# A change to a kernel

A Trainium2 kernel in raw Bass. Each change is traced through the code before it is run; then its result is given, and at the end why.

## The inputs

From the reference program:

~~~python
D_MODEL = 1024
BATCH = 1
SEQ = 1024
DEPTH = 1
GRID_W = 64
CTX_LEN = 256
N_MOD = 6
DIFF_HEADS = 4
DIFF_DH = 64
DIFF_VD = 2 * DIFF_DH
ATTN_WIDTH = DIFF_HEADS * DIFF_VD
HY_WIDTH = D_MODEL - ATTN_WIDTH
HY_ORDER = 2
HY_DIRS = 2
HY_EMB_DIM = 33
HY_BANDS = (HY_EMB_DIM - 1) // 2
HY_FILTER_ORDER = 64
HY_DECAY_TARGET = 1e-2
HY_FAST_DECAY_PCT = 0.3
HY_SLOW_DECAY_PCT = 1.5
Q_COLS = DIFF_HEADS * 2 * DIFF_DH
K_COLS = Q_COLS
V_COLS = ATTN_WIDTH
HY_COLS = (HY_ORDER + 1) * HY_WIDTH
IN_COLS = Q_COLS + K_COLS + V_COLS + HY_COLS
MIX_WIDTH = ATTN_WIDTH + HY_WIDTH
D_FF = 2816
SHORT_CONV = 3
ROPE_BASE = 10000.0
QBLOCK = 128
EPS = 1e-6
F32 = jnp.float32
CHUNK = 64
LEFT_CHUNKS = 8
HEAD_DIM = 64
N_HEADS_A = 8
N_HEADS_B = 8
WIDTH_A = N_HEADS_A * HEAD_DIM
WIDTH_B = N_HEADS_B * HEAD_DIM
MAX_REL = 128
N_REL = 2 * MAX_REL + 1
QUERY_BLOCK = 128
CONV_WIDTH = 3
IN_WIDTH = 3 * WIDTH_A + 3 * WIDTH_B + 2 * D_MODEL
_drawn_inputs = setup_inputs
def setup_inputs(seed=0):
    out = dict(first_inputs(seed))
    for name, value in second_inputs(seed + 1).items():
        if name != "x":
            out[name + "_2"] = value
    return out
def setup_inputs(seed=0):
    import zlib
    import numpy as np
    out = dict(_drawn_inputs(seed))
    spreads = {}
    factors = {'b_mod': 3.11,
     'norm_mix': 8.0,
     'norm_ffn': 8.0,
     'lam_q1': 8.0,
     'lam_k1': 8.0,
     'lam_q2': 5.138,
     'lam_k2': 22.221,
     'subln': 8.0,
     'hy_conv_b': 5.324,
     'hy_freq': 8.0,
     'hy_norm': 8.0,
     'ffn_conv_b': 8.0,
     'norm1_g_2': 5.795,
     'q_norm_g_2': 8.0,
     'k_norm_g_2': 8.0,
     'rel_bias_2': 6.343,
     'norm2_g_2': 3.804,
     'ffn_conv_b_2': 7.855}
    for name, (base, spread) in spreads.items():
        noise = np.random.default_rng([zlib.crc32(name.encode()), seed]).standard_normal(out[name].shape)
        drawn = base * np.exp(spread * noise) if base else spread * noise
        out[name] = __import__('jax').numpy.asarray(drawn.astype(out[name].dtype))
    for name, factor in factors.items():
        out[name] = (out[name] * factor).astype(out[name].dtype)
    return out
~~~

## The kernel

This version passes the check below. Parts that the changes do not touch are left out, as marked.

~~~python
from contextlib import ExitStack
import math
import numpy as np
import concourse.bass as bass
from concourse import mybir
F32 = mybir.dt.float32
F32R = mybir.dt.float32r
ALU = mybir.AluOpType
ACT = mybir.ActivationFunctionType
AX = mybir.AxisListType
S, D, C = 1024, 1024, 256
DFF = 2816
# ... lines 13 to 16 left out
EPS = 1e-6
# ... lines 18 to 24 left out
SOFF = {}
_o = 0
for _n, _c in SMALL:
    SOFF[_n] = _o
    _o += _c
NSMALL = _o
# ... lines 31 to 38 left out
    for _ in range(2):
# ... lines 40 to 60 left out
    for _ in range(2):
        out += [("dfwd", i) for i in range(8)] + [("dinv", i) for i in range(8)]
    out += [("wout", i) for i in range(8)]
    def ffn(up, down):
        h = NF // 2
        for fh in range(2):
            for f in range(fh * h, fh * h + h):
                out.append((up, f))
                out.append((up, NF + f))
            for _ in range(2):
                out.extend((down, f) for f in range(fh * h, fh * h + h))
# ... lines 72 to 79 left out
def _build(nc, A, OUT, ctx):
    def sem(name):
        return ctx.enter_context(nc.semaphore(name))
    class Queue:
        def __init__(self, name, engine):
            self.e, self.sem, self.n, self.seen = engine, sem("s_" + name), 0, {}
            self.k = 0
        def wait(self, *toks):
# ... lines 88 to 91 left out
        def __call__(self, f, *toks, sig=True):
            self.wait(*toks)
# ... lines 94 to 99 left out
        def here(self):
            return (self.sem, self.n)
# ... lines 102 to 114 left out
    def dma(eng, key, dst, src, *toks):
        if key not in dma_s:
            dma_s[key], dma_n[key] = sem("d_" + key), 0
        if dma_n[key]:
            eng.wait((dma_s[key], dma_n[key]))
        eng.wait(*toks)
        dma_n[key] += 16
        eng.e.dma_start(dst, src).then_inc(dma_s[key], 16)
        return (dma_s[key], dma_n[key])
    def fence():
        PH.append((pe.k,act.k,dve.k))
        toks = [q.here() for q in (pe, act, dve, pool) if q.n] + [(dma_s[k], dma_n[k]) for k in dma_s if not k.startswith("raw")]
        for q in (act, dve, pool):
            q.wait(*toks)
    def sbx(stack, name, shape, dt=F32):
        return stack.enter_context(nc.sbuf_tensor(name, shape, dt))
    H = sbx(ctx, "H", [128, 2, 8, 1024], F32R)
    HL = sbx(ctx, "HL", [128, NH, 2, 1024], F32R)
    RAW = sbx(ctx, "RAW", [128, NR, 1024])
    small = sbx(ctx, "small", [128, NSMALL])
    ident = sbx(ctx, "ident", [128, 128])
    ones = sbx(ctx, "ones", [128, 128])
    modx = sbx(ctx, "modx", [128, 48])
    modc = sbx(ctx, "modc", [128, 16])
    gsc = sbx(ctx, "gsc", [128, 40])
    lamb = sbx(ctx, "lamb", [128, 8])
    PS = ctx.enter_context(nc.psum_tensor("PS", [128, 8, 512], F32))
    def scr(name, shape):
        return nc.dram_tensor(name, shape, F32, kind="Internal").ap()
# ... lines 144 to 148 left out
    d_x = scr("scr_x", [8, 128, 1024])
# ... lines 150 to 152 left out
    def sm(name, i=0, p=128):
        return small[0:p, SOFF[name] + i:SOFF[name] + i + 1]
    t_small = [dma(sp, "c0", small[:, :], A["small"][:, :]), dma(sp, "c1", ident[:, :], A["ident"][:, :])]
    t_ones = dve(lambda e: e.memset(ones[:, :], 1.0))
    sched = schedule()
    class Stream:
# ... lines 159 to 165 left out
        def pump(self):
            while self.nd < len(sched) and (self.nd < NR or self.raw_free[self.nd - NR] is not None):
                j = self.nd
                name, k = sched[j]
                src = A["w_" + name][k]
                self.load[j] = dma(sp, f"raw{j % NR}", RAW[:, j % NR, :], src, self.raw_free[j - NR] if j >= NR else None)
                self.nd += 1
            while self.ns < len(sched) and self.ns <= self.i + LA and self.ns < self.nd:
# ... lines 174 to 182 left out
                t1 = act(lambda e, r=r, h=h: e.activation(h[:, 0, :], r, ACT.Copy), self.load[j], w)
                t2 = dve(lambda e, r=r, h=h: e.tensor_tensor(h[:, 1, :], r, h[:, 0, :].bitcast(F32), ALU.subtract),
# ... lines 185 to 204 left out
        def done(self, tok):
# ... lines 206 to 208 left out
            else:
                self.hl_free.append([tok])
            self.i += 1
            self.pump()
    W = Stream()
    def mm(out, l, r, start, stop, toks=(), sig=False, grp=False):
        pe.k += (l.dtype == F32)
        return pe(lambda e: e.matmul(out, l, r, start=start, stop=stop, skip_group_check=grp), toks, sig=sig)
    def tr(out, x, toks=(), sig=False):
        return pe(lambda e: e.transpose(out, x, ident[:, :]), toks, sig=sig)
    bank = [None] * 8
    def mm3(out, lh, ll, rh, rl, first, last, toks=(), sig=False):
        mm(out, lh, rh, first, False, toks)
        mm(out, lh, rl, False, False)
        return mm(out, ll, rh, False, last, sig=sig)
    pair = [0]
    npair = [4]
    def next_pair():
# ... lines 227 to 240 stand in the diff
    def Hl(k, h):
        return H[:, 1, k, h * 512:(h + 1) * 512]
    def two(b):
        return PS[:, b:b + 2, :].rearrange("p a n -> p (a n)")
    def split_to(hi, lo, src, toks, free=None):
        t1 = act(lambda e: e.activation(hi, src, ACT.Copy), toks, free)
        t2 = dve(lambda e: e.tensor_tensor(lo, src, hi.bitcast(F32), ALU.subtract), toks, free, t1)
        return [t1, t2]
# ... lines 249 to 251 left out
    cc = small[:, SOFF["c"]:SOFF["c"] + 16]
    t1 = act(lambda e: e.activation(sg[:, :], cc, ACT.Silu), t_small)
    tcs = [dve(lambda e, i=i: e.tensor_copy(csl[:, :, i], sg[:, 8 * i:8 * i + 8]), t1) for i in range(2)]
    tl = [dve(lambda e, i=i: e.tensor_tensor(lt[:, i:i + 1], sm(f"lam_q{i + 1}", 0, 64), sm(f"lam_k{i + 1}", 0, 64), ALU.mult), t_small) for i in range(2)]
    t = mm(PS[:, 6, 0:2], ones[0:64, :], lt[:, :], True, True, [tl, t_ones, bank[6]], sig=True)
    t = act(lambda e: e.activation(lamb[:, 0:2], PS[:, 6, 0:2], ACT.Exp), t)
    bank[6] = t
    t = dve(lambda e: e.tensor_tensor(lamb[:, 2:3], lamb[:, 1:2], lamb[:, 0:1], ALU.subtract), t)
    t_lam = dve(lambda e: e.tensor_scalar(lamb[:, 3:4], lamb[:, 2:3], LAM_INIT, None, ALU.subtract), t)
    t_sub = dve(lambda e: e.tensor_scalar(lamb[:, 4:5], sm("subln"), 1.0 - LAM_INIT, None, ALU.mult), t_small)
    def mod_unit(j):
        u, ut = W.take("wmod", j)
        for k in range(8):
            t = mm(PS[:, 7, 2 * j:2 * j + 2], u[:, k * 128:(k + 1) * 128], csl[:, k, :], k == 0, k == 7,
# ... lines 266 to 281 stand in the diff
    Rc = sbx(xs_, "Rc", [128, 256])
    npair[0] = 3
    with ExitStack() as g:
        w4 = sbx(g, "w4", [64, 2048])
        dl = sbx(g, "dl", [128, 2048])
        zf = sbx(g, "zf", [33, 1024])
        w1 = sbx(g, "w1", [33, 64])
        w23 = sbx(g, "w23", [64, 128])
# ... lines 290 to 298 left out
        tc = [dma(sp, "c2", w4[:, :], A["hy_w4"][:, :]), dma(sp, "c3", dl[:, :], A["deltas"][:, :]),
              dma(sp, "c4", zf[:, :], A["zf"][:, :]), dma(sp, "c5", w1[:, :], A["hy_w1"][:, :]),
              dma(sp, "c6", w23[:, 0:64], A["hy_w2"][:, :]), dma(sp, "c7", w23[:, 64:128], A["hy_w3"][:, :]),
              dma(sp, "c8", fcol[:, :], A["fcol"][:, :])]
        W.pump()
        txc = dma(sp, "xc", xc, A["ctxT"].rearrange("k p n -> p k n"))
        txl = [dma(sp, f"x{i}", X[:, i, :], A["xT"][i]) for i in range(8)]
        for j in range(2):
            mod_unit(j)
        sums = {}
# ... lines 309 to 329 left out
        for layer in range(3):
# ... lines 331 to 336 left out
            a0, a1, a2 = ha[0], ha[1], ha[2 + layer % 2]
# ... lines 338 to 347 left out
            ct = act(lambda e, a2=a2: e.activation(a2[:, :], a0[:, :], ACT.Sin), t)
            cur = a2
        t_h3 = ct
        t_sq = [sums[1024], sums[256]]
# ... lines 352 to 355 left out
        for o in range(2):
            t_H = []
            for mt in range(8):
                b = next_pair()
                s = mt % 2
                tw = act(lambda e, s=s, o=o, mt=mt: e.activation(win[:, s, :], dl[:, o * 1024:(o + 1) * 1024], ACT.Exp,
                                                                scale=fcol[:, mt:mt + 1]), tc, t_hw[s])
                for c in range(2):
                    tm = mm(PS[:, b + c, :], h3[:, mt * 128:(mt + 1) * 128], w4[:, (2 * o + c) * 512:(2 * o + c + 1) * 512],
                            True, True, [t_h3, tc, bank[b + c]], sig=True)
                th = dve(lambda e, b=b, s=s: e.tensor_tensor(hw[:, s, :], two(b), win[:, s, :], ALU.mult), tm, tw, t_eo[s])
                bank[b] = bank[b + 1] = th
                t_hw[s] = th
                te = dve(lambda e, s=s, mt=mt: e.scalar_tensor_tensor(eo[:, s, 0:512], hw[:, s, 512:1024], fcol[:, 8 + mt:9 + mt],
                                                                    hw[:, s, 0:512], ALU.mult, ALU.add), th, t_H[mt - 2] if mt >= 2 else None, t_used)
                tp = pool(lambda e, s=s: e.tensor_tensor(eo[:, s, 512:1024], hw[:, s, 0:512], hw[:, s, 512:1024], ALU.subtract),
                          th, t_H[mt - 2] if mt >= 2 else None, t_used)
# ... lines 373 to 380 stand in the diff
                    b = next_pair()
                    off = part * 512
                    for par in range(2):
                        for k in range(4):
                            kk = 4 * par + k
                            w = slice(kk * 128, (kk + 1) * 128)
                            t = mm3(PS[:, b + par, :], u[:, 0, w], u[:, 1, w], H[:, 0, kk, off:off + 512], H[:, 1, kk, off:off + 512],
                                    k == 0, k == 3, [ut, t_H[kk], bank[b + par]], sig=(k == 3))
# ... lines 389 to 394 left out
                    tk = act(lambda e, s=s, b=b: e.activation(ks[:, s, :], PS[:, b + 1, :], ACT.Copy), t)
                    bank[b + 1] = tk
                    x1 = dve(lambda e, s=s, b=b, ti=ti: e.tensor_tensor(ko[:, ti, 0:512], PS[:, b, :], ks[:, s, :], ALU.add), t, tk, t_ko[ti])
                    x2 = dve(lambda e, s=s, b=b, ti=ti: e.tensor_tensor(ko[:, ti + 1, 0:512], PS[:, b, :], ks[:, s, :], ALU.subtract), t, tk, t_ko[ti + 1])
                    bank[b] = x2
                    act.wait(x2)
                    t_ko[ti] = dma(pool, f"ko{ti}", d_K[8 * o + ft][:, off:off + 512], ko[:, ti, 0:512], x1)
                    t_ko[ti + 1] = dma(pool, f"ko{ti + 1}", d_K[8 * o + 4 + ft][:, off:off + 512], ko[:, ti + 1, 0:512], x2)
            t_used = pe.here()
        fence()
    t = t_last
    b0 = SOFF["b_mod"]
# ... lines 407 to 412 stand in the diff
    t_gc = dve(lambda e: e.scalar_tensor_tensor(gsc[:, 8:16], modc[:, 8:16], 1.0, nm, ALU.add, ALU.mult), tc_)
    t_mod = [t_gx, t_gc, tx, tc_]
    heads = ctx.enter_context(ExitStack())
    q_ = sbx(heads, "q1", [128, 2, 2, 1024])
    k_ = sbx(heads, "k1", [128, 2, 1280])
    v_ = sbx(heads, "v1", [128, 2, 10, 128])
    free_head = [None, None]
    tld = {}
    def load_head(h, *toks):
        s = h % 2
        w = [free_head[s], toks]
        tld[h] = [dma(pool, f"hq{s}", q_[0:64, s, 0, :], d_q[h][0:64], w), dma(pool, f"hr{s}", q_[64:128, s, 1, :], d_q[h][64:128], w),
                  dma(pool, f"hk{s}", k_[:, s, :], d_k[h], w),
                  dma(pool, f"hv{s}", v_[:, s], d_v[:, :, h * 128:(h + 1) * 128].rearrange("t p n -> p t n"), w), t_qz]
    with ExitStack() as g:
# ... lines 428 to 431 left out
        txc = dma(sp, "xc", xc, A["ctxT"].rearrange("k p n -> p k n"), act.here(), dve.here(), pool.here(), pe.here(), t_ko)
        trp = [dma(sp, "c9", rope[:, :, :], A["rope"][:, :, :]), dma(sp, "c10", perm[:, :], A["perm"][:, :])]
        def norm_in(src, toks, R, width, gcol, shcol, Hd, hfree):
            xs, gs, sh = ([f(i) for i in range(8)] for f in (src, gcol, shcol))
            out = []
            for i in range(8):
                x, g_, h_, hi, lo = xs[i], gs[i], sh[i], Hd(0, i), Hd(1, i)
                t = dve(lambda e: e.scalar_tensor_tensor(x, x, g_, R[:, 0:width], ALU.mult, ALU.mult), toks[i], t_rx, t_rc, t_mod)
                t1 = act(lambda e: e.activation(hi, x, ACT.Identity, bias=h_), t, hfree)
                t2 = dve(lambda e: e.scalar_tensor_tensor(lo, x, h_, hi.bitcast(F32), ALU.add, ALU.subtract), t1, hfree)
# ... lines 442 to 460 left out
        def values(hsrc_h, hsrc_l, htok, ntile, name, first, dst, more):
            for u_ in range(4):
                u, ut = W.take(name, first + u_)
                for i in range(ntile):
                    for k in range(2):
                        kt = 2 * u_ + k
# ... lines 467 to 492 left out
        def rope_job(b, tg, dst):
            s, s2 = evs(), evs()
            traw = act(lambda e: e.activation(ev[:, s, :], two(b), ACT.Copy), tg, evf[s])
            bank[b] = bank[b + 1] = traw
            def later():
                tt = None
                tp = pool(lambda e: e.tensor_tensor(ev[:, s2, :], ev[:, s, :], rope[:, 0, :], ALU.mult), traw, evf[s2], trp)
                for h in range(2):
                    sl = slice(h * 512, (h + 1) * 512)
# ... lines 502 to 509 left out
        for n in range(8):
            u, ut = W.take("wqkv", n)
            b, tg = gemm_unit(u, ut, Hh, Hl, t_Hx)
# ... lines 513 to 553 left out
        t_mod2 = dve(lambda e: e.scalar_tensor_tensor(gsc[:, 16:24], modx[:, 32:40], 1.0, small[:, nf:nf + 8], ALU.add, ALU.mult), t)
# ... lines 555 to 561 left out
    with ExitStack() as g:
        E = sbx(g, "E1", [128, 2, 2, 1280])
# ... lines 564 to 672 left out
    with ExitStack() as g:
        QR = sbx(g, "QR", [128, 2, 8, 1024], F32R)
        z = sbx(g, "z", [128, 4, 1024])
        kt_ = sbx(g, "kt", [128, 2, 1024])
        tp_ = sbx(g, "tp", [128, 2, 1024])
        t_z = [dma(sp, f"z{c}", z[:, c, :], d_hy[c], act.here(), dve.here(), pool.here(), pe.here(), t_ao, [(dma_s[k], dma_n[k]) for k in ("ev0", "ev1", "ev2", "ev3", "ev4", "ev5")]) for c in range(4)]
        tpf, ktf = [None, None], [None, None]
        t_PM = None
        for o in range(2):
            for c in range(4):
                s = c % 2
                x1 = dve(lambda e, s=s, c=c: e.tensor_tensor(tp_[:, s, 0:512], z[:, c, 0:512], z[:, c, 1023:511:-1], ALU.add), t_z[c], tpf[s])
                x2 = dve(lambda e, s=s, c=c: e.tensor_tensor(tp_[:, s, 512:1024], z[:, c, 0:512], z[:, c, 1023:511:-1], ALU.subtract), t_z[c], tpf[s])
# ... lines 686 to 689 left out
            for st_ in range(4):
                for pm in range(2):
                    b = 4 * pm + st_
                    sl = slice(pm * 512, (pm + 1) * 512)
                    t1 = act(lambda e, b=b, sl=sl, st_=st_: e.activation(H[:, 0, 4 + st_, sl], PS[:, b, :], ACT.Copy), tm, t_PM)
                    t2 = dve(lambda e, b=b, sl=sl, st_=st_: e.tensor_tensor(H[:, 1, 4 + st_, sl], PS[:, b, :], H[:, 0, 4 + st_, sl].bitcast(F32), ALU.subtract), t1, t_PM)
# ... lines 696 to 698 left out
            for ft in range(8):
                s = ft % 2
                tk = dma(pool, f"kt{s}", kt_[:, s, :], d_K[8 * o + ft], ktf[s])
                u, ut = W.take("dfwd", ft)
                b = 2 * (ft % 2)
                for pm in range(2):
                    for k in range(4):
                        w = slice(pm * 512 + k * 128, pm * 512 + (k + 1) * 128)
                        sl = slice(pm * 512, (pm + 1) * 512)
# ... lines 708 to 710 left out
                U, V = PS[:, b, :], PS[:, b + 1, :]
                Kr, Ki = kt_[:, s, 0:512], kt_[:, s, 512:1024]
                a, c_ = tp_[:, s, 0:512], tp_[:, s, 512:1024]
                x1 = dve(lambda e, a=a, U=U, Kr=Kr: e.tensor_tensor(a, U, Kr, ALU.mult), t, tk, tpf[s])
                x2 = dve(lambda e, c_=c_, V=V, Kr=Kr: e.tensor_tensor(c_, V, Kr, ALU.mult), t, tk, tpf[s])
# ... lines 716 to 724 left out
            for ft in range(8):
                u, ut = W.take("dinv", ft)
                for c in range(4):
                    for pm in range(2):
                        cs = slice(pm * 512 + c * 128, pm * 512 + (c + 1) * 128)
                        ts = slice(pm * 512, (pm + 1) * 512)
                        t = mm3(PS[:, 2 * c + pm, :], QR[:, 0, ft, cs], QR[:, 1, ft, cs], u[:, 0, ts], u[:, 1, ts], ft == 0, ft == 7,
                                [ut, t_QR[ft], bank[2 * c + pm]], sig=(ft == 7 or (c == 3 and pm == 1)))
# ... lines 733 to 736 left out
            for c in range(4):
                s = c % 2
                tk = dma(pool, f"kt{s}", kt_[:, s, :], d_hy[4 + 4 * o + c], ktf[s])
                a, b_ = PS[:, 2 * c, :], PS[:, 2 * c + 1, :]
                sk = small[:, SOFF["hy_skip"] + 4 * o + c:SOFF["hy_skip"] + 4 * o + c + 1]
                z1, z2 = z[:, c, 0:512], z[:, c, 1023:511:-1]
                x1 = dve(lambda e, z1=z1, a=a, sk=sk: e.scalar_tensor_tensor(z1, z1, sk, a, ALU.mult, ALU.add), t_z[c])
                x2 = dve(lambda e, z2=z2, a=a, sk=sk: e.scalar_tensor_tensor(z2, z2, sk, a, ALU.mult, ALU.add), t_z[c])
                x3 = dve(lambda e, z1=z1, b_=b_: e.tensor_tensor(z1, z1, b_, ALU.add), x1)
                x4 = dve(lambda e, z2=z2, b_=b_: e.tensor_tensor(z2, z2, b_, ALU.subtract), x2)
                bank[2 * c] = bank[2 * c + 1] = x4
                x5 = dve(lambda e, c=c, s=s: e.tensor_tensor(z[:, c, :], z[:, c, :], kt_[:, s, :], ALU.mult), x3, x4, tk)
                ktf[s] = x5
                t_z[c] = x5
        ta = None
        for c in range(4):
            if c == 0:
                ta = act(lambda e: e.activation(tp_[:, 0, :], z[:, 0, :], ACT.Square), t_z[0], tpf)
# ... lines 755 to 761 stand in the diff
            x = dve(lambda e, c=c, gn=gn: e.scalar_tensor_tensor(z[:, c, :], z[:, c, :], gn, kt_[:, 0, :], ALU.mult, ALU.mult), tr_)
            t_hy.append(split_to(H[:, 0, 4 + c, :], H[:, 1, 4 + c, :], z[:, c, :], x, t_PM))
        t_H = [t_ao[2 * i:2 * i + 2] for i in range(4)] + t_hy
        fence()
    def out_proj(g, X, acc, tmp, xsrc, gate, units, t_H, key):
        ta = None
        tx = []
        fr = [None, None]
        fq = [None, None]
        t_in = {}
        for n in range(8):
            s = n % 2
            t_in[n] = dma(pool, f"{key}{s}", tmp[:, s, :], xsrc[n], fr[s])
# ... lines 775 to 780 stand in the diff
            else:
                x = dve(lambda e, n=n, s=s, p=p: e.tensor_tensor(X[:, n, :], p, tmp[:, s, :], ALU.add), tg, t_in[n])
            bank[b] = bank[b + 1] = x
            if n == 0:
                ta = act(lambda e: e.activation(acc[:, :], X[:, 0, :], ACT.Square), x)
            else:
                y = act(lambda e, n=n, s=s: e.activation(tmp[:, s, :], X[:, n, :], ACT.Square), x)
# ... lines 788 to 809 stand in the diff
        cv = sbx(g, "cv" + up, [128, 2, 1024])
        hs = sbx(g, "hs" + up, [128, 3, 2, 512], F32R)
        cvf = [None, None]
        hsf = [None] * 3
# ... lines 814 to 826 stand in the diff
                def conv(o, p, col, tg, free, second=second):
                    sfx = "_2" if second else ""
                    nc_ = 2 * NF if second else NF
                    cwo, cbo = SOFF["ffn_conv_w" + sfx], SOFF["ffn_conv_b" + sfx]
                    w = [small[:, cwo + nc_ * q + col:cwo + nc_ * q + col + 1] for q in range(3)]
                    bb = small[:, cbo + col:cbo + col + 1]
                    if second:
                        t = act(lambda e: e.activation(o, p, ACT.Identity, bias=bb, scale=w[2]), tg, free)
                        t = dve(lambda e: e.scalar_tensor_tensor(o[:, 1:1024], p[:, 0:1023], w[1], o[:, 1:1024], ALU.mult, ALU.add), t)
                        return dve(lambda e: e.scalar_tensor_tensor(o[:, 2:1024], p[:, 0:1022], w[0], o[:, 2:1024], ALU.mult, ALU.add), t)
                    t = act(lambda e: e.activation(o, p, ACT.Identity, bias=bb, scale=w[1]), tg, free)
                    t = dve(lambda e: e.scalar_tensor_tensor(o[:, 1:1024], p[:, 0:1023], w[0], o[:, 1:1024], ALU.mult, ALU.add), t)
                    return dve(lambda e: e.scalar_tensor_tensor(o[:, 0:1023], p[:, 1:1024], w[2], o[:, 0:1023], ALU.mult, ALU.add), t)
# ... lines 840 to 846 stand in the diff
                if second:
                    tb = conv(cv[:, cs, :], pb, NF + f, tg, cvf[cs])
                    bank[b] = bank[b + 1] = tb
                    t_hid[i] = dve(lambda e, i=i, cs=cs: e.tensor_tensor(hid[:, i, :], hid[:, i, :], cv[:, cs, :], ALU.mult), tb, tga)
                    cvf[cs] = t_hid[i]
                else:
                    t_hid[i] = dve(lambda e, i=i, pb=pb: e.tensor_tensor(hid[:, i, :], pb, hid[:, i, :], ALU.mult), tg, tga)
                    bank[b] = bank[b + 1] = t_hid[i]
            def hsplit(hf, i):
# ... lines 856 to 858 left out
                r = split_to(hs[:, s, 0, :], hs[:, s, 1, :], hid[:, i, hf * 512:(hf + 1) * 512], t_hid[i], hsf[s])
                return s, r
            seq = [(hf, i) for hf in range(2) for i in range(nh)]
            pend = [hsplit(*seq[0]), hsplit(*seq[1])]
            for n, (hf, i) in enumerate(seq):
                s, r = pend.pop(0)
                u, ut = W.take(down, fh * nh + i)
                for dt_ in range(8):
                    w = slice(dt_ * 128, (dt_ + 1) * 128)
                    t = mm3(PS[:, dt_, :], u[:, 0, w], u[:, 1, w], hs[:, s, 0, :], hs[:, s, 1, :], i == 0, i == nh - 1,
                            [ut, r, bank[dt_]], sig=(i == nh - 1 or dt_ == 7))
                    if i == nh - 1:
                        sl = slice(hf * 512, (hf + 1) * 512)
                        if dt_ == 0:
                            hids = []
                        hids.append(t)
                W.done(t)
                hsf[s] = t
                if n + 2 < len(seq):
                    pend.append(hsplit(*seq[n + 2]))
                if i == nh - 1:
                    for dt_ in range(8):
                        xs = X[:, dt_, sl]
                        if gate is not None:
                            x = dve(lambda e, xs=xs, dt_=dt_: e.scalar_tensor_tensor(xs, PS[:, dt_, :], gate(dt_), xs, ALU.mult, ALU.add), hids[dt_])
# ... lines 884 to 902 stand in the diff
        with ExitStack() as g2:
# ... lines 904 to 934 stand in the diff
    k_ = sbx(heads, "k2", [128, 2, 1024])
    v_ = sbx(heads, "v2", [128, 2, 8, 128])
    t_qz = [dve(lambda e: e.memset(q_[64:128, :, 0, :], 0.0)), dve(lambda e: e.memset(q_[0:64, :, 1, :], 0.0))]
    pair_free = [None, None]
    tld = {}
    def load_pair(n, *toks):
        br, p, s = n // 4, n % 4, n % 2
        w = [pair_free[s], toks]
        tld[n] = [dma(pool, f"hq{s}", q_[0:64, s, 0, :], d_qk2[8 * br + p][0:64], w),
                  dma(pool, f"hr{s}", q_[64:128, s, 1, :], d_qk2[8 * br + p][64:128], w),
                  dma(pool, f"hk{s}", k_[:, s, :], d_qk2[8 * br + 4 + p], w),
                  dma(pool, f"hv{s}", v_[:, s], d_v2[br][:, :, p * 128:(p + 1) * 128].rearrange("t p n -> p t n"), w), t_qz]
    with ExitStack() as g:
# ... lines 948 to 950 left out
        t_bo = dma(sp, "c11", bones[:, :], A["bones"][:, :], act.here(), dve.here(), pe.here())
# ... lines 952 to 960 left out
        def qknorm(b, tg, dst, gain):
            s, s2 = evs(), evs()
            traw = act(lambda e: e.activation(ev[:, s, :], two(b), ACT.Copy), tg, evf[s])
            bank[b] = bank[b + 1] = traw
            tq = pool(lambda e: e.tensor_tensor(ev[:, s2, :], ev[:, s, :], ev[:, s, :], ALU.mult), traw, evf[s2])
            r = rkn[0] % 2
            rkn[0] += 1
            def later():
                for h in range(2):
                    sl = slice(h * 512, (h + 1) * 512)
                    t = mm(PS[:, 6 + h, :], bones[:, :], ev[:, s2, sl], True, True, [tq, t_bo, bank[6 + h]], sig=True)
                t = dve(lambda e: e.tensor_scalar(Rk[:, r, :], two(6), 1.0 / 64, EPS, ALU.mult, ALU.add), t, rkf[r])
                bank[6] = bank[7] = t
                evf[s2] = t
                t = act(lambda e: e.activation(Rk[:, r, :], Rk[:, r, :], ACT.Sqrt), t)
                t = dve(lambda e: e.reciprocal(Rk[:, r, :], Rk[:, r, :]), t)
                t = dve(lambda e: e.scalar_tensor_tensor(ev[:, s, :], ev[:, s, :], gain, Rk[:, r, :], ALU.mult, ALU.mult), t)
                rkf[r] = t
                evf[s] = dma(pool, f"ew{s}", dst, ev[:, s, :], t)
            return later
        for vs in range(2):
            for u_ in range(4):
                u, ut = W.take("proj2", 32 + 4 * vs + u_)
                for i in range(8):
                    for k in range(2):
# ... lines 986 to 992 stand in the diff
                if i % 2:
                    te = act(lambda e, s=s, i=i: e.activation(ev[:, s, 0:512], PS[:, i, :], ACT.Copy), t, evf[s])
                else:
                    te = dve(lambda e, s=s, i=i: e.tensor_copy(ev[:, s, 0:512], PS[:, i, :]), t, evf[s])
                bank[i] = te
                evf[s] = dma(pool, f"ew{s}", d_v2[vs][i], ev[:, s, 0:512], te)
# ... lines 999 to 1005 stand in the diff
            later = qknorm(b, tg, d_qk2[n], sm("q_norm_g_2") if n < 4 else sm("k_norm_g_2"))
# ... lines 1007 to 1013 stand in the diff
            bank[b] = bank[b + 1] = t
            evf[s] = dma(pool, f"ew{s}", d_qk2[n], ev[:, s, :], t)
        stored = [(dma_s[k], dma_n[k]) for k in dma_s if k[:2] == "ew"]
        load_pair(0, stored)
# ... lines 1018 to 1024 stand in the diff
            bank[b] = bank[b + 1] = t
            evf[s] = dma(pool, f"ew{s}", d_g[n - 16], ev[:, s, :], t)
        npair[0] = 4
        fence()
    with ExitStack() as g:
        B = sbx(g, "B2", [128, 8, 640])
        NS = 5
        E = sbx(g, "E2", [128, NS, 1025])
# ... lines 1033 to 1036 left out
        tB = dma(pool, "c12", B[:, :, :], A["bias2"].rearrange("h p n -> p h n"))
        tB = [tB, pool(lambda e: e.memset(B[0:64, :, 576:640], -1e30), tB)]
        tB.append(pool(lambda e: e.memset(B[64:128, :, 0:64], -1e30), tB))
        t_one = dve(lambda e: e.memset(E[:, :, 1024:1025], 1.0))
        t_H = [[], []]
# ... lines 1042 to 1046 left out
        def span(br, t):
            lo = max(0, t - 4) if br == 0 else 0
            return lo, (t + 1 - lo) * 128
        def scores(j):
            br, h, t = jobs[j]
            s = j % NS
            lo, n = span(br, t)
# ... lines 1054 to 1069 left out
        def exponents(j):
# ... lines 1071 to 1079 left out
            x1 = act(lambda e: e.activation(keep, p, ACT.Sigmoid, scale=-0.125), tm, slot_E[s])
            x2 = act(lambda e: e.activation(take, p, ACT.Sigmoid, scale=0.125), tm, slot_E[s], bias_read[0])
            bank[b] = bank[b + 1] = x2
            dk, dt_ = keep[:, n - 128:n], take[:, n - 128:n]
            y1 = pool(lambda e: e.affine_select(out=dk, in_=dk, compare_op=ALU.is_gt, fill=1.0, base=0, pattern=[[-1, 128]], channel_multiplier=1), x1)
            y2 = pool(lambda e: e.affine_select(out=dt_, in_=dt_, compare_op=ALU.is_gt, fill=0.0, base=0, pattern=[[-1, 128]], channel_multiplier=1), x2)
# ... lines 1086 to 1097 left out
        def turn(j):
            br, h, t = jobs[j]
            s, i = j % NS, t % 4
            lo, n = span(br, t)
            src = E[:, s, :] if br == 0 else Sc[:, s, :]
            for c in range(0, n // 128, 4):
# ... lines 1104 to 1108 left out
                ps = PS[:, b, 0:m * 128].rearrange("p (k n) -> p k n", k=m)
# ... lines 1110 to 1117 left out
        def values_of(j):
# ... lines 1119 to 1138 left out
            hi = H[:, 0, 4 * br + p, gr * 512:(gr + 1) * 512]
            lo_ = H[:, 1, 4 * br + p, gr * 512:(gr + 1) * 512]
            t1 = act(lambda e: e.activation(hi, PS[:, ob, :], ACT.Copy), tm)
            t2 = dve(lambda e: e.tensor_tensor(lo_, PS[:, ob, :], hi.bitcast(F32), ALU.subtract), t1)
# ... lines 1143 to 1166 left out
    with ExitStack() as g:
# ... lines 1168 to 1171 left out
        for n in range(8):
            s = 2 * (n % 2)
            l1 = dma(pool, f"g{s}", gt[:, s, :], d_g[n], gf[s])
            l2 = dma(pool, f"g{s + 1}", gt[:, s + 1, :], d_g[8 + n], gf[s + 1])
            u, ut = W.take("br", n)
            ba, ta_ = gemm_unit(u, ut, lambda k, h: Hh(k, h), lambda k, h: Hl(k, h), [t_H[0]] * 8, nk=4)
            bb, tb_ = gemm_unit(u, ut, lambda k, h: Hh(4 + k, h), lambda k, h: Hl(4 + k, h), [t_H[1]] * 8, nk=4, koff=4)
            W.done(tb_)
            x1 = dve(lambda e, n=n, s=s, ba=ba: e.tensor_tensor(mixed[:, n, :], two(ba), gt[:, s, :], ALU.mult), ta_, l1)
            bank[ba] = bank[ba + 1] = x1
            x2 = dve(lambda e, s=s, bb=bb: e.tensor_tensor(gt[:, s + 1, :], two(bb), gt[:, s + 1, :], ALU.mult), tb_, l2)
            bank[bb] = bank[bb + 1] = x2
            x3 = pool(lambda e, n=n, s=s: e.tensor_tensor(mixed[:, n, :], mixed[:, n, :], gt[:, s + 1, :], ALU.add), x1, x2)
            gf[s], gf[s + 1] = x1, x3
            tmx.append(x3)
        hfree = pe.here()
        t_H = [split_to(H[:, 0, i, :], H[:, 1, i, :], mixed[:, i, :], tmx[i], hfree) for i in range(8)]
        fence()
    with ExitStack() as g:
        X = sbx(g, "X2", [128, 8, 1024])
        acc = sbx(g, "acc2", [128, 1024])
        with ExitStack() as g2:
# ... lines 1194 to 1204 stand in the diff
    f64, f32 = np.float64, np.float32
    K = {}
    K["ident"] = np.eye(128, dtype=f32)
    b = np.zeros((128, 128), f32)
    b[:64, :64] = 1
    b[64:, 64:] = 1
    K["bones"] = b
    inv = (f32(10000.0) ** (-np.arange(16, dtype=f32) / f32(16))).astype(f32)
# ... lines 1213 to 1242 left out
    fr = np.arange(512)
# ... lines 1244 to 1309 left out
def kernel(**inputs):
# ... lines 1311 to 1315 left out
    for n, a in arrays.items():
        A[n] = nc.dram_tensor(f"in_{n}", a.shape, mybir.dt.from_np(a.dtype), kind="ExternalInput").ap()
        feed[f"in_{n}"] = a
    OUT = nc.dram_tensor("out_0", (8, 128, 1024), F32, kind="ExternalOutput").ap()
# ... lines 1320 to 1324 left out
~~~

## The check

Each version is built for the chip and then run in the instruction-level simulator with its race detector on. The run must end, and the outputs must be finite and agree with the reference within bounds. A version can fail by a data race, a semaphore race, a deadlock, NaN or inf, wrong values, a read of memory that it has not written, or a refusal by the build. The simulator fills memory that was never written with NaN and refuses most reads of bytes that still belong to an earlier tile.

## Change 1, to the kernel above

~~~diff
--- before.py
+++ after.py
@@ -227,14 +227,14 @@
         p = pair[0] % npair[0]
         pair[0] += 1
         return 2 * p
-    def gemm_unit(unit, utok, rhs_h, rhs_l, rtok, nk=8, halves=2, width=512, koff=0):
+    def gemm_unit(unit, utok, rhs_h, rhs_l, rtok, nk=8, halves=2, width=512, koff=0, byhalf=False):
         b = next_pair()
         for h in range(halves):
             o = PS[:, b + h, 0:width]
             for k in range(nk):
                 w = slice((koff + k) * 128, (koff + k + 1) * 128)
                 t = mm3(o, unit[:, 0, w], unit[:, 1, w], rhs_h(k, h), rhs_l(k, h), k == 0, k == nk - 1,
-                        [utok, rtok[k], bank[b + h]], sig=(k == nk - 1))
+                        [utok, rtok[k][h] if byhalf else rtok[k], bank[b + h]], sig=(k == nk - 1))
         return b, t
     def Hh(k, h):
         return H[:, 0, k, h * 512:(h + 1) * 512]
@@ -266,16 +266,18 @@
                    [ut, tcs, bank[7]], sig=(k == 7))
         W.done(t)
         return t
-    def stat(R, b, acc, toks, n, width=1024, scale=1.0 / 1024):
-        t = None
-        for h in range(0, width, 512):
-            w = min(512, width - h)
-            t = mm(PS[:, b + h // 512, 0:w], ones[:, :], acc[:, h:h + w], True, True, [toks, t_ones, bank[b + h // 512]], sig=True)
-        src = two(b)[:, 0:width]
-        t = dve(lambda e: e.tensor_scalar(R[:, 0:width], src, scale, EPS, ALU.mult, ALU.add), t)
-        bank[b] = bank[b + 1] = t
-        t = act(lambda e: e.activation(R[:, 0:width], R[:, 0:width], ACT.Sqrt), t)
-        return dve(lambda e: e.reciprocal(R[:, 0:width], R[:, 0:width]), t)
+    def stat(R, b, acc, toks, width=1024, scale=1.0 / 1024):
+        out = []
+        for h in range((width + 511) // 512):
+            w = min(512, width)
+            r = R[:, h * 512:h * 512 + w]
+            t = mm(PS[:, b + h, 0:w], ones[:, :], acc[:, h * 512:h * 512 + w], True, True,
+                   [toks[h] if isinstance(toks, list) else toks, t_ones, bank[b + h]], sig=True)
+            t = dve(lambda e: e.tensor_scalar(r, PS[:, b + h, 0:w], scale, EPS, ALU.mult, ALU.add), t)
+            bank[b + h] = t
+            t = act(lambda e: e.activation(r, r, ACT.Sqrt), t)
+            out.append(dve(lambda e: e.reciprocal(r, r), t))
+        return out
     xs_ = ctx.enter_context(ExitStack())
     X = sbx(xs_, "Xp", [128, 8, 1024])
     Rx = sbx(xs_, "Rx", [128, 1024])
@@ -373,8 +375,8 @@
                 t_eo[s] = [te, tp]
                 t_H.append(split_to(H[:, 0, mt, :], H[:, 1, mt, :], eo[:, s, :], [te, tp], t_used))
             if o == 0:
-                t_rx = stat(Rx, next_pair(), Rx, sums[1024], 8)
-                t_rc = stat(Rc, next_pair(), Rc, sums[256], 8, 256)
+                t_rx = stat(Rx, next_pair(), Rx, sums[1024])
+                t_rc = stat(Rc, next_pair(), Rc, sums[256], 256)
             for part in range(2):
                 for ft in range(4):
                     u, ut = W.take(("fcos", "fsin")[part], ft)
@@ -407,6 +409,7 @@
     mv = PS[:, 7, 0:96].rearrange("p (j c) -> p c j", c=2)
     tx = dve(lambda e: e.tensor_tensor(modx[:, 0:16], mv[:, 0, 0:16], small[:, b0:b0 + 16], ALU.add), t, t_small)
     tc_ = dve(lambda e: e.tensor_tensor(modc[:, 0:16], mv[:, 1, 0:16], small[:, b0:b0 + 16], ALU.add), t, t_small)
+    bank[7] = [tx, tc_]
     n0 = SOFF["norm_mix"]
     nm = small[:, n0:n0 + 8]
     t_gx = dve(lambda e: e.scalar_tensor_tensor(gsc[:, 0:8], modx[:, 8:16], 1.0, nm, ALU.add, ALU.mult), tx)
@@ -755,7 +758,7 @@
             else:
                 t = act(lambda e, c=c: e.activation(tp_[:, 1, :], z[:, c, :], ACT.Square), t_z[c], tpf, ta)
                 ta = dve(lambda e: e.tensor_tensor(tp_[:, 0, :], tp_[:, 0, :], tp_[:, 1, :], ALU.add), t, ta)
-        tr_ = stat(kt_[:, 0, :], 0, tp_[:, 0, :], [ta, ktf], 4, 1024, 1.0 / 512)
+        tr_ = stat(kt_[:, 0, :], 0, tp_[:, 0, :], [[ta, ktf]] * 2, 1024, 1.0 / 512)
         t_hy = []
         for c in range(4):
             gn = sm("hy_norm", c)
@@ -775,6 +778,23 @@
             u, ut = W.take(units, n)
             b, tg = gemm_unit(u, ut, Hh, Hl, t_H)
             W.done(tg)
+            if n == 7:
+                tl = []
+                for h in range(2):
+                    sl = slice(h * 512, (h + 1) * 512)
+                    xs, ps, ts, ac = X[:, 7, sl], PS[:, b + h, :], tmp[:, s, sl], acc[:, sl]
+                    if gate is not None:
+                        x = dve(lambda e: e.scalar_tensor_tensor(xs, ps, gate(7), ts, ALU.mult, ALU.add), tg, t_in[n])
+                    else:
+                        x = dve(lambda e: e.tensor_tensor(xs, ps, ts, ALU.add), tg, t_in[n])
+                    bank[b + h] = x
+                    y = act(lambda e: e.activation(ts, xs, ACT.Square), x)
+                    tl.append(y)
+                for h in range(2):
+                    sl = slice(h * 512, (h + 1) * 512)
+                    ts, ac = tmp[:, s, sl], acc[:, sl]
+                    tl[h] = dve(lambda e: e.tensor_tensor(ac, ac, ts, ALU.add), tl[h], ta)
+                return tx, tl
             p = two(b)
             if gate is not None:
                 x = dve(lambda e, n=n, s=s, p=p: e.scalar_tensor_tensor(X[:, n, :], p, gate(n), tmp[:, s, :], ALU.mult, ALU.add), tg, t_in[n])
@@ -788,22 +808,27 @@
                 ta = dve(lambda e, s=s: e.tensor_tensor(acc[:, :], acc[:, :], tmp[:, s, :], ALU.add), y, ta)
             fr[s] = ta
             tx.append(x)
-        return tx, ta
-    def to_H(X, R, tr_, tmp, gcol, shcol, hfree, toks=None):
+    def to_H(X, R, tr_, tmp, gcol, shcol, hfree, toks=None, h0=0, h1=2, ntmp=4):
         out = []
-        fr = [None, None]
-        for i in range(8):
-            s = i % 2
-            t = dve(lambda e, i=i, s=s: e.scalar_tensor_tensor(tmp[:, s, :], X[:, i, :], gcol(i), R[:, :], ALU.mult, ALU.mult), tr_, fr[s], toks)
-            if shcol is None:
-                t1 = act(lambda e, i=i, s=s: e.activation(H[:, 0, i, :], tmp[:, s, :], ACT.Copy), t, hfree)
-                t2 = dve(lambda e, i=i, s=s: e.tensor_tensor(H[:, 1, i, :], tmp[:, s, :], H[:, 0, i, :].bitcast(F32), ALU.subtract), t1, hfree)
-            else:
-                t1 = act(lambda e, i=i, s=s: e.activation(H[:, 0, i, :], tmp[:, s, :], ACT.Identity, bias=shcol(i)), t, hfree)
-                t2 = dve(lambda e, i=i, s=s: e.scalar_tensor_tensor(H[:, 1, i, :], tmp[:, s, :], shcol(i), H[:, 0, i, :].bitcast(F32), ALU.add, ALU.subtract), t1, hfree)
-            fr[s] = [t1, t2]
-            out.append([t1, t2])
+        for h in range(h0, h1):
+            sl = slice(h * 512, (h + 1) * 512)
+            for i in range(8):
+                q = to_n[0] % ntmp
+                to_n[0] += 1
+                x, r, o, hi, lo, g_ = X[:, i, sl], R[:, sl], tmp(q), H[:, 0, i, sl], H[:, 1, i, sl], gcol(i)
+                eng = pool if i % 3 == 2 and shcol is None else dve
+                t = dve(lambda e: e.scalar_tensor_tensor(o, x, g_, r, ALU.mult, ALU.mult), tr_[h], to_free.get(q), toks)
+                if shcol is None:
+                    t1 = act(lambda e: e.activation(hi, o, ACT.Copy), t, hfree)
+                    t2 = eng(lambda e: e.tensor_tensor(lo, o, hi.bitcast(F32), ALU.subtract), t1, t, hfree)
+                else:
+                    s_ = shcol(i)
+                    t1 = act(lambda e: e.activation(hi, o, ACT.Identity, bias=s_), t, hfree)
+                    t2 = dve(lambda e: e.scalar_tensor_tensor(lo, o, s_, hi.bitcast(F32), ALU.add, ALU.subtract), t1, hfree)
+                to_free[q] = [t1, t2]
+                out.append([t1, t2])
         return out
+    to_n, to_free = [0], {}
     def ffn(g, X, t_H, up, down, second, gate, acc, last):
         nh = NF // 2
         hid = sbx(g, "hid" + up, [128, nh, 1024])
@@ -814,13 +839,14 @@
         hn = 0
         t_hid = [None] * nh
         hid_free = None
-        ta = None
+        sqf = hidf = None
+        ta = []
         tx = []
         for fh in range(2):
             for i in range(nh):
                 f = fh * nh + i
                 u, ut = W.take(up, f)
-                b, tg = gemm_unit(u, ut, Hh, Hl, t_H)
+                b, tg = gemm_unit(u, ut, Hh, Hl, t_H, byhalf=True)
                 W.done(tg)
                 pa = two(b)
                 cs = i % 2
@@ -840,7 +866,7 @@
                 tcv = conv(hid[:, i, :], pa, f, tg, hid_free)
                 bank[b] = bank[b + 1] = tcv
                 u, ut = W.take(up, NF + f)
-                b, tg = gemm_unit(u, ut, Hh, Hl, t_H)
+                b, tg = gemm_unit(u, ut, Hh, Hl, t_H, byhalf=True)
                 W.done(tg)
                 pb = two(b)
                 tga = act(lambda e, i=i: e.activation(hid[:, i, :], hid[:, i, :], ACT.Silu if second else ACT.Gelu), tcv)
@@ -884,19 +910,28 @@
                         else:
                             x = dve(lambda e, xs=xs, dt_=dt_: e.tensor_tensor(xs, PS[:, dt_, :], xs, ALU.add), hids[dt_])
                         bank[dt_] = x
+                        tx.append(x)
                         if fh == 1 and last:
-                            tx.append(dma(pool, f"out{dt_}{hf}", OUT[dt_][:, sl], xs, x))
-                        elif fh == 1:
-                            if dt_ == 0:
-                                ta = act(lambda e, xs=xs, sl=sl: e.activation(acc[:, sl], xs, ACT.Square), x)
-                            else:
-                                c2 = dt_ % 2
-                                y = act(lambda e, xs=xs, c2=c2: e.activation(cv[:, c2, 0:512], xs, ACT.Square), x, cvf[c2])
-                                ta = dve(lambda e, sl=sl, c2=c2: e.tensor_tensor(acc[:, sl], acc[:, sl], cv[:, c2, 0:512], ALU.add), y, ta)
-                                cvf[c2] = ta
-                            tx.append(x)
+                            tx[-1] = dma(pool, f"out{dt_}{hf}", OUT[dt_][:, sl], xs, x)
+                    if fh == 1 and not last:
+                        s1, s2 = acc[:, sl], cv[:, hf, 512:1024]
+                        for dt_ in range(8):
+                            xs, x, g_ = X[:, dt_, sl], tx[-8 + dt_], sm("final_norm", dt_)
+                            a1 = s1 if dt_ == 0 else cv[:, 0, 0:512]
+                            a2 = s2 if dt_ == 0 else cv[:, 1, 0:512]
+                            if dt_ and hf:
+                                a1, a2 = hid[:, dt_, 0:512], hid[:, dt_, 512:1024]
+                            w = [dve.here(), sqf]
+                            y2 = act(lambda e: e.activation(a2, xs, ACT.Square, scale=g_), x, w if dt_ == 0 or hf == 0 else None)
+                            y1 = pool(lambda e: e.tensor_tensor(a1, xs, xs, ALU.mult), x, w if dt_ == 0 or hf == 0 else None, hidf)
+                            if dt_:
+                                y2 = dve(lambda e: e.tensor_tensor(s2, s2, a2, ALU.add), y2)
+                                y1 = pool(lambda e: e.tensor_tensor(s1, s1, a1, ALU.add), y1)
+                            sqf = [y1, y2]
+                        ta.append([y1, y2])
+                        hidf = None
             hid_free = [dve.here(), act.here()]
-        return tx, ta
+        return tx, ta, hid, cv, hid_free
     with ExitStack() as g:
         X = sbx(g, "X1", [128, 8, 1024])
         acc = sbx(g, "acc1", [128, 1024])
@@ -904,31 +939,39 @@
             tmp = sbx(g2, "tmp1", [128, 2, 1024])
             R = sbx(g2, "R1", [128, 1024])
             tx, ta = out_proj(g2, X, acc, tmp, A["xT"], lambda n: modx[:, 16 + n:17 + n], "wout", t_H, "xi")
-            tr_ = stat(R, 4, acc, ta, 8)
-            t_H = to_H(X, R, tr_, tmp, lambda i: gsc[:, 16 + i:17 + i], lambda i: modx[:, 24 + i:25 + i], pe.here(), t_mod2)
+            hfree = pe.here()
+            tr_ = stat(R, next_pair(), acc, ta)
+            to = to_H(X, R, tr_, lambda q: tmp[:, q // 2, q % 2 * 512:q % 2 * 512 + 512], lambda i: gsc[:, 16 + i:17 + i],
+                      lambda i: modx[:, 24 + i:25 + i], hfree, t_mod2)
+            t_H = [(to[i], to[8 + i]) for i in range(8)]
             fence()
         with ExitStack() as g2:
-            tx, ta = ffn(g2, X, t_H, "up", "down", False, lambda n: modx[:, 40 + n:41 + n], acc, False)
-            fence()
-        with ExitStack() as g2:
-            tmp = sbx(g2, "tmp2", [128, 2, 1024])
-            R = sbx(g2, "R2", [128, 1024])
-            tr_ = stat(R, 4, acc, ta, 8)
-            ta = None
-            fr = [None, None]
-            ts_ = []
+            tx, ta, hid, cv, tmpf = ffn(g2, X, t_H, "up", "down", False, lambda n: modx[:, 40 + n:41 + n], acc, False)
+            RR, R1, G = hid[:, 0, :], hid[:, 1, :], gsc[:, 24:32]
+            fn, n1 = SOFF["final_norm"], SOFF["norm1_g_2"]
+            t_G = dve(lambda e: e.tensor_tensor(G, small[:, fn:fn + 8], small[:, n1:n1 + 8], ALU.mult))
+            tr_, t_m1, to = [], [], []
+            for h in range(2):
+                sl = slice(h * 512, (h + 1) * 512)
+                r, m1, b = RR[:, sl], R1[:, sl], 2 * h
+                u1 = mm(PS[:, b, :], ones[:, :], acc[:, sl], True, True, [ta[h], bank[b]], sig=True)
+                u2 = mm(PS[:, b + 1, :], ones[:, :], cv[:, h, 512:1024], True, True, [ta[h], bank[b + 1]], sig=True)
+                x = dve(lambda e: e.tensor_scalar(r, PS[:, b, :], EPS / 1024, EPS * EPS, ALU.mult, ALU.add), u1, tmpf)
+                x1 = dve(lambda e: e.tensor_scalar(m1, PS[:, b, :], 1.0 / 1024, EPS, ALU.mult, ALU.add), u1, tmpf)
+                bank[b] = x1
+                x = dve(lambda e: e.scalar_tensor_tensor(r, PS[:, b + 1, :], 1.0 / 1024, r, ALU.mult, ALU.add), u2, x)
+                bank[b + 1] = x
+                x = act(lambda e: e.activation(r, r, ACT.Sqrt), x)
+                tr_.append(dve(lambda e: e.reciprocal(r, r), x))
+                t_m1.append(x1)
+                to += to_H(X, RR, tr_ if h else tr_ * 2, lambda q: hid[:, 2 + q // 2, q % 2 * 512:q % 2 * 512 + 512],
+                           lambda i: G[:, i:i + 1], None, None, [t_G, tmpf], h, h + 1, 8)
+            t_H = [(to[i], to[8 + i]) for i in range(8)]
+            x = act(lambda e: e.activation(R1, R1, ACT.Sqrt), t_m1)
+            x = dve(lambda e: e.reciprocal(R1, R1), x)
             for i in range(8):
-                s = i % 2
-                t = dve(lambda e, i=i: e.scalar_tensor_tensor(X[:, i, :], X[:, i, :], sm("final_norm", i), R[:, :], ALU.mult, ALU.mult), tr_)
-                ts_.append(dma(pool, f"xs{i}", d_x[i], X[:, i, :], t))
-                if i == 0:
-                    ta = act(lambda e: e.activation(acc[:, :], X[:, 0, :], ACT.Square), t)
-                else:
-                    y = act(lambda e, i=i, s=s: e.activation(tmp[:, s, :], X[:, i, :], ACT.Square), t, fr[s])
-                    ta = dve(lambda e, s=s: e.tensor_tensor(acc[:, :], acc[:, :], tmp[:, s, :], ALU.add), y, ta)
-                    fr[s] = ta
-            tr_ = stat(R, 6, acc, ta, 8)
-            t_H = to_H(X, R, tr_, tmp, lambda i: sm("norm1_g_2", i), None, pe.here(), fr)
+                y = dve(lambda e, i=i: e.scalar_tensor_tensor(X[:, i, :], X[:, i, :], sm("final_norm", i), R1, ALU.mult, ALU.mult), x, to)
+                dma(pool, f"xs{i}", d_x[i], X[:, i, :], y)
             fence()
     heads = ctx.enter_context(ExitStack())
     q_ = sbx(heads, "q2", [128, 2, 2, 1024])
@@ -986,7 +1029,7 @@
                         kt = 2 * u_ + k
                         w = slice(k * 512, (k + 1) * 512)
                         t = mm3(PS[:, i, :], H[:, 0, kt, i * 128:(i + 1) * 128], H[:, 1, kt, i * 128:(i + 1) * 128], u[:, 0, w], u[:, 1, w],
-                                kt == 0, kt == 7, [ut, t_H[kt], bank[i]], sig=(k == 1))
+                                kt == 0, kt == 7, [ut, t_H[kt][i // 4], bank[i]], sig=(k == 1))
                 W.done(t)
             for i in range(8):
                 s = evs()
@@ -999,7 +1042,7 @@
         later = None
         for n in range(8):
             u, ut = W.take("proj2", n)
-            b, tg = gemm_unit(u, ut, Hh, Hl, t_H)
+            b, tg = gemm_unit(u, ut, Hh, Hl, t_H, byhalf=True)
             W.done(tg)
             if later:
                 later()
@@ -1007,7 +1050,7 @@
         later()
         for n in range(8, 16):
             u, ut = W.take("proj2", n)
-            b, tg = gemm_unit(u, ut, Hh, Hl, t_H)
+            b, tg = gemm_unit(u, ut, Hh, Hl, t_H, byhalf=True)
             W.done(tg)
             s = evs()
             t = act(lambda e, s=s, b=b: e.activation(ev[:, s, :], two(b), ACT.Copy), tg, evf[s])
@@ -1018,7 +1061,7 @@
         load_pair(1, stored)
         for n in range(16, 32):
             u, ut = W.take("proj2", n)
-            b, tg = gemm_unit(u, ut, Hh, Hl, t_H)
+            b, tg = gemm_unit(u, ut, Hh, Hl, t_H, byhalf=True)
             W.done(tg)
             s = evs()
             t = act(lambda e, s=s, b=b: e.activation(ev[:, s, :], two(b), ACT.Sigmoid), tg, evf[s])
@@ -1194,11 +1237,13 @@
             tmp = sbx(g2, "tmp3", [128, 2, 1024])
             R = sbx(g2, "R4", [128, 1024])
             tx, ta = out_proj(g2, X, acc, tmp, d_x, None, "wout2", t_H, "xj")
-            tr_ = stat(R, 4, acc, ta, 8)
-            t_H = to_H(X, R, tr_, tmp, lambda i: sm("norm2_g_2", i), None, pe.here())
+            hfree = pe.here()
+            tr_ = stat(R, next_pair(), acc, ta)
+            to = to_H(X, R, tr_, lambda q: tmp[:, q // 2, q % 2 * 512:q % 2 * 512 + 512], lambda i: sm("norm2_g_2", i), None, hfree)
+            t_H = [(to[i], to[8 + i]) for i in range(8)]
             fence()
         with ExitStack() as g2:
-            tx, _ = ffn(g2, X, t_H, "up2", "down2", True, None, acc, True)
+            tx = ffn(g2, X, t_H, "up2", "down2", True, None, acc, True)[0]
             sp.wait(tx)
     assert W.i == len(sched)
 def constants():
~~~

### Trace

1. Hunks in order.
   - `gemm_unit` gains `byhalf`, waiting on `rtok[k][h]`.
   - `stat` works per 512-half, drops its `n` argument and returns a list.
   - Calls for `Rx`, `Rc` and `kt_` follow the new signature.
   - `bank[7] = [tx, tc_]` is added after the modulation reads.
   - `out_proj` treats n == 7 in halves and returns a list.
   - `to_H` runs per half, with ring tokens in a shared dict `to_free`.
   - `ffn` collects two square sums, in `acc` and `cv[:, hf, 512:1024]`, using Pool, and returns `hid, cv, hid_free`.
   - The block between the ffns now works inside the `g2` of ffn 1, using `hid`.
   - Consumers use `byhalf` or `t_H[kt][i // 4]`; the last block follows.

2. `stat` closures. The lambdas use `r`, `w`, `b`, `h` without default binding. `Queue.__call__(self, f, *toks)` has its body left out, but unchanged code such as `norm_in` closes over loop variables `x`, `g_` the same way, and `.then_inc` needs the instruction at the call, so evaluation at the call is the reading.
   For width 256, `(256+511)//512` = 1 trip with w = 256. For 1024, two trips with columns 0:512 and 512:1024. `toks[h] if isinstance(toks, list)`: are `sums[1024]` and `sums[256]` lists? Their producer is in the omitted part of the early section. `t_sq = [sums[1024], sums[256]]` does not tell. A (sem, n) tuple would pass whole.

3. In-place statistics: `stat(Rx, next_pair(), Rx, ...)`. Half 0 matmul reads `Rx[:, 0:512]`, then `tensor_scalar` writes the same columns after token t. Half 1 reads 512:1024, disjoint. The in-place write waits on its own matmul. `stat(kt_[:, 0, :], 0, tp_[:, 0, :], [[ta, ktf]] * 2, ...)`: toks[h] is `[ta, ktf]`, and the DVE write to `kt_` follows the matmul that waited on `ktf`. Closed. The old version set `bank[b+1]` even for width 256; the new one leaves it as it was, for a bank never used there.

4. Consumers of `t_rx` and `tr_` as lists: `norm_in` passes `t_rx, t_rc` to `wait`, which takes nested lists elsewhere (`[tl, t_ones, bank[6]]`). The `hy_norm` step passes `tr_` likewise. Closed.

5. `bank[7] = [tx, tc_]`. `mod_unit` writes bank 7 and `mv` reads it; the new token holds later bank-7 writers until both reads end. It replaces whatever token stood there, but the readers follow `t`, the last matmul. Does a further `mod_unit` follow with more reads (`t_mod2` uses modx 32:40)? Those later units wait on `bank[7]`; that is only stricter, and the tokens lie on DVE instructions already issued.

6. `out_proj`, n = 7, s = 1. `t_in[7]` waits on `fr[1]`. For each half, `xs` is X[:, 7, sl], and the Square writes `tmp[:, 1, sl]` over the residual just read, after x. The add reads `acc` and waits on `tl[h]` and `ta` from n = 6. `gate(7)` is a [128,1] column. `tx` omits n = 7, but its tokens are covered because `tl` follows x for both halves. PSUM reads by half: bank b + h, one reader. Tuple `tl` is a list, so `stat` indexes per half.

7. `hfree = pe.here()` precedes the `stat` matmuls; all wout gemms that read H were issued before, with signals at k == nk-1, and PE count `n` includes the last. `stat(R, next_pair(), ...)` waits on `bank[b+h]`; fine.
   H writes of the lo half: `to_H` h = 0 writes H[:, :, i, 0:512].

8. `to_H` first call: ntmp 4 maps q to `tmp[:, q//2, half]`. Do these writes collide with the squares in `tmp[:, s]` of `out_proj`? The h = 0 pass writes all four quarters, including `tmp[:, 1, 512:1024]`, while `tl[1]` on DVE reads it. The wait list is `tr_[0]`, `to_free.get(q)` and `t_mod2`. The half-0 matmul behind `tr_[0]` is passed `tl[0]`, not `tl[1]`. Question: is the write at q = 3 ordered after the add of half 1? That add is a DVE instruction issued before `stat`, and `stat`'s half-1 DVE steps were also issued earlier on DVE: its `tensor_scalar` waited on the half-1 matmul, which waited on `tl[1]`. DVE's queue is in order and that wait has passed before `to_H` issues. tmp[:, 0, :] was read by the n = 6 add, which `tl` waited on through `ta`. Closed.

9. `to_free` is shared across three calls. Call 1 leaves q = 0..3 tokens; call 2 uses ntmp 8 with `to_n` at 16; call 3 starts at 32 with ntmp 4. Stale tokens are old completed ticks; harmless. The fresh buffers themselves need protection: in call 2 `hid[:, 2..5]` with toks `[t_G, tmpf]`.

10. `to_H` Pool branch: `eng = pool if i % 3 == 2 and shcol is None`, a `tensor_tensor` over SBUF operands only, waiting on t and t1. Legal. Is `lo` being F32R from Pool an issue? Rounding producers exist for DVE and ACT; lo is written by the same kind of op. H through Pool is not seen before in print; the Trainium skill does not say it is refused.

11. `hfree=None` in call 2: H writes after ffn 1. The up gemms read H; `tmpf` = `[dve.here(), act.here()]` taken at the end of fh = 1. DVE steps there waited on the last down matmuls, which PE executes in order after the up gemms. DVE `t` carries toks, and t1 follows t, so H is free. Closed.

12. `ffn` squares, hf = 0: s1 = acc[:, 0:512], s2 = cv[:, 0, 512:1024]; temporaries cv[:, 0, 0:512] and cv[:, 1, 0:512]. For `second` False cv is otherwise idle. dt_ = 1: w = `[dve.here(), sqf]`, so Pool's write of a1 waits on prior steps. hf = 0 each trip waits on sqf, both adds. hf = 1: s2 = cv[:, 1, 512:1024], temporaries `hid[:, dt_, ...]` for dt_ 1..7, with w None. Is `hid[:, 1..7]` still being read? hid is read by `hsplit` on ACT and DVE for hf = 1, i = 1..7.

13. For y2 (ACT) writes hid[:, dt_, 512:1024], which is exactly what `hsplit(1, i)` reads: `act` Copy and `dve` subtract on hid[:, i, 512:1024]. ACT waits x, a DVE residual update issued after all hsplits; x waits on `hids[dt_]`, the last matmul, which waited on the last split r. Splits for earlier i are covered by earlier matmuls in PE order. Pool's a1 waits x as well; hid[:, dt_, 0:512] was read by hf = 0 splits. So `hidf` None is harmless. Each dt_ has its own slot, so no reuse.

14. Pool `tensor_tensor(s1, s1, a1)` waits y1, its own product, and the previous s1 add? At hf = 1, dt_ = 2: y1 add waits on the product y1 of dt_ = 2, a Pool token later than the previous add, as a Pool count. Pool instructions on one engine complete in order per core, and partitions match. DVE s2 add waits y2 (ACT of this dt_) only; the previous s2 add is on DVE without a wait. Question: does anything order two neighbouring DVE adds on s2?

15. At hf = 0, y2 waits `w` with sqf, so add n+1 follows add n through ACT. At hf = 1, w is None for dt_ ≥ 1, so add(2) waits only on ACT. The Trainium skill's VectorE page says the pipeline drain does not make a same-engine read-after-write safe without a semaphore. Whether `Queue.__call__` adds a self-wait stands in lines left out, so this stays a suspicion. The surrounding code passes such tokens explicitly (`y, ta`).

16. The reuse of `hid` after `ffn`. Returned `hid_free = [dve.here(), act.here()]` has no Pool token. At hf = 1 Pool writes and reads hid[:, dt_, 0:512] for dt_ 1..7. Afterwards, at h = 0, `x1` writes `R1[:, 0:512]`, which is hid[:, 1, 0:512], waiting on `u1` and `tmpf`. `u1` waits on `ta[0]`, the hf = 0 pair, and `bank[0]`, a DVE token. `tmpf` covers the last DVE add and the last ACT Square of hf = 1; those waited on ACT tokens and x, never on Pool's hf = 1 products. Pool's `y1` for dt_ = 1, hf = 1 writes hid[:, 1, 0:512] and its add reads it. Nothing orders `x1` against either.

17. The same holds for `to_H` at h = 0: `tr_ * 2` gives `tr_[0]`, which rests on ta[0]; o for q = 0 is hid[:, 2, 0:512], still Pool's scratch for dt_ = 2. Slots 3, 4, 5 repeat it. Only h = 1 matmuls wait on `ta[1]`, and DVE waits on them after the h = 0 writes. No token from Pool at hf = 1 reaches DVE earlier, so this follows to a failure.

18. Remaining places. `t_H[kt][i // 4]`: 128-row tile i lies in half i // 4; correct. The final X rewrite waits on `to`, all 32 tokens. The mathematics, var·EPS + EPS² plus the weighted mean, matches 1/(sqrt(v+EPS)·sqrt(second+EPS)), since multiplying the second term by v+EPS gives that form. `ffn(...)[0]` unpacks properly, and `last` appends the DMA token in place.

19. Ranking: the Pool scratch in `hid[:, 1..5, 0:512]` against DVE's h = 0 writes is unordered on every schedule, and the detector works from ordering. The s2 chain, if unprotected, is also a data race and would be met earlier. The forecast is a data race.

Verdict before the run: it fails with a data race (chance of passing: 6 in 100).

### Result

The version failed with a data race.

~~~text
RaceCondition: Single-core race (core 0)
READ(cvup) without proper synchronization with prior op WRITE(cvup) which is DVE instruction #1050, but this READ is only synchronized with DVE instructions through #1049.
Prior Instruction I-13399 : DVE TensorTensor wait:S[s_act]>=639 out=[dt.float32@cvup_set+1536:[[2048, 128], [1, 512]]] in=[dt.float32@cvup_set+1536:[[2048, 128], [1, 512]], dt.float32@hidup_set+1536:[[11264, 128], [1, 512]]] op=AluOpType.add  update:S[s_dve]++1
Current Instruction I-13405 : DVE TensorTensor wait:S[s_act]>=640 out=[dt.float32@cvup_set+1536:[[2048, 128], [1, 512]]] in=[dt.float32@cvup_set+1536:[[2048, 128], [1, 512]], dt.float32@hidup_set+2560:[[11264, 128], [1, 512]]] op=AluOpType.add  update:S[s_dve]++1
~~~

## Trying a fix

Step 15 names it: `hidup` offsets 1536 and 2560 are `dt_` 1 and 2 at `hf == 1`; I-13405 reads `s2`, waiting `s_act>=640` but not for I-13399, DVE #1050. Pass the add `sqf[1]`. Steps 16 and 17's missing Pool token joins `hid_free`.

~~~diff
--- before.py
+++ after.py
@@ -926,10 +926,10 @@
                             y1 = pool(lambda e: e.tensor_tensor(a1, xs, xs, ALU.mult), x, w if dt_ == 0 or hf == 0 else None, hidf)
                             if dt_:
-                                y2 = dve(lambda e: e.tensor_tensor(s2, s2, a2, ALU.add), y2)
+                                y2 = dve(lambda e: e.tensor_tensor(s2, s2, a2, ALU.add), y2, sqf[1])
                                 y1 = pool(lambda e: e.tensor_tensor(s1, s1, a1, ALU.add), y1)
                             sqf = [y1, y2]
                         ta.append([y1, y2])
                         hidf = None
-            hid_free = [dve.here(), act.here()]
+            hid_free = [dve.here(), act.here(), pool.here()]
         return tx, ta, hid, cv, hid_free
     with ExitStack() as g:
~~~

Each `s2` add now waits for the add before it; at `dt_` 1 the token is the ACT square. Through `tmpf`, `x1` and `to_H` also wait for the last Pool access to `hid`. Both tokens belong to instructions issued earlier, so no waiting cycle forms, and no space is added. What remains is code past the failure that has not run yet: Pool writing the low part of `H`, the combined statistics and the last block. Chance of passing: 80 in 100.

The patched version passed the check.

The run confirms both edits together; the `hid_free` hunk was not tested alone, and the patched version was not run on a chip. The patch cures the fault: each `s2` add waits on the one before. Through `tmpf`, DVE's first half after `ffn` gives up its overlap with Pool's `hf` = 1 sums; for `r` in slot 0, which is not Pool scratch, that is more order than needed.

## Why change 1 failed

The rule comes from the message: DVE program order is no substitute for a wait. Before the change the running sum passed its own last token, `y, ta`. In the change, with `hf` = 0, every Square waited on `sqf`, so the chain was closed there; `None` opened it.

A second rule follows from the code, not from a message: a token list that frees a buffer has to cover every engine that still uses it. `hid_free` had no Pool token.

For a chip, the Trainium skill's VectorE page says that the drain does not make a same-engine read-after-write safe, and gives stale reads of a per-partition statistic used as a scalar operand and of a tile's tail. Whether this add, over 512 whole columns and with an ACT wait between, would read stale values on a chip is unclear; it was not run there.

The trace in hindsight. The forecast of a data race was right. Step 15 had met the reported fault, but left it open because the body of `Queue.__call__` is left out. The message settles it: no self-wait covers #1050.

Step 19 ranks the Pool scratch of steps 16 and 17 as the main fault; that pair was not reported. By the printed code it is real in the failing version, though no run showed it. The patched version lacks it, because `hid_free` now carries `pool.here()`.

Steps 2 and 15 rested on left-out lines.

To carry over. When a running sum on one engine is given a fast path that drops a wait for some trips, check that each add is still ordered after the add before it, by a wait (on that add's token, on a later token of the same engine, or through another engine's token) or an explicit drain. When another engine joins the work on a buffer, check that the tokens that free the buffer cover that engine's last use too, by its own token or through another engine's.
